# A change to a kernel

A Trainium2 kernel in Tile for eight cores. Each change is traced through the code before it is run; then its result is given, and at the end why.

## The inputs

From the reference program:

~~~python
D_MODEL = 1024
BATCH = 1
SEQ = 512
DEPTH = 2
CHUNK = 64
Q_BLOCK = 128
N_MIXERS = 2
ATTN_HEADS = 8
ATTN_HEAD_DIM = 64
ATTN_WIDTH = ATTN_HEADS * 2 * ATTN_HEAD_DIM
ROPE_DIM = ATTN_HEAD_DIM // 4
ROPE_THETA = 500000.0
CONV_WIDTH = 3
CONV_CH = D_MODEL
D_FF = -(-8 * D_MODEL // (3 * 256)) * 256
ALPHA = (2 * DEPTH) ** 0.25
BETA = (8 * DEPTH) ** -0.25
N_ATTN_LAYERS = (DEPTH + 1) // 2
N_CONV_LAYERS = DEPTH // 2
LN_EPS = 1e-5
NEG_INF = -1e30
kernel_name = "hybrid_diffattn_shortconv_deepnorm"
_drawn_inputs = setup_float32
def setup_float32(seed: int = 0) -> dict:
    key = jax.random.key(0)
    ks = jax.random.split(key, 18)
    f32 = jnp.float32
    def nrm(k, shape, scale):
        return jax.random.normal(k, shape, f32) * scale
    NA, NC, Dh = N_ATTN_LAYERS, N_CONV_LAYERS, ATTN_HEAD_DIM
    return {
        'x': nrm(ks[0], (BATCH, SEQ, D_MODEL), 1.0),
        'attn_w_qkv': nrm(ks[1], (NA, D_MODEL, 3 * ATTN_WIDTH), D_MODEL ** -0.5),
        'attn_w_o': nrm(ks[2], (NA, ATTN_WIDTH, D_MODEL), ATTN_WIDTH ** -0.5 * BETA),
        'attn_lambda_q1': nrm(ks[3], (NA, Dh), 0.1),
        'attn_lambda_k1': nrm(ks[4], (NA, Dh), 0.1),
        'attn_lambda_q2': nrm(ks[5], (NA, Dh), 0.1),
        'attn_lambda_k2': nrm(ks[6], (NA, Dh), 0.1),
        'attn_subln_g': 1.0 + nrm(ks[7], (NA, 2 * Dh), 0.02),
        'conv_w_in': nrm(ks[8], (NC, D_MODEL, 3 * CONV_CH), D_MODEL ** -0.5),
        'conv_w': nrm(ks[9], (NC, CONV_WIDTH, CONV_CH), CONV_WIDTH ** -0.5),
        'conv_w_out': nrm(ks[10], (NC, CONV_CH, D_MODEL), CONV_CH ** -0.5 * BETA),
        'ffn_w_gate': nrm(ks[11], (DEPTH, D_MODEL, D_FF), D_MODEL ** -0.5),
        'ffn_w_up': nrm(ks[12], (DEPTH, D_MODEL, D_FF), D_MODEL ** -0.5),
        'ffn_w_down': nrm(ks[13], (DEPTH, D_FF, D_MODEL), D_FF ** -0.5 * BETA),
        'ln1_g': 1.0 + nrm(ks[14], (DEPTH, D_MODEL), 0.02),
        'ln1_b': nrm(ks[15], (DEPTH, D_MODEL), 0.02),
        'ln2_g': 1.0 + nrm(ks[16], (DEPTH, D_MODEL), 0.02),
        'ln2_b': nrm(ks[17], (DEPTH, D_MODEL), 0.02),
    }
def setup_float32(seed=0):
    import zlib
    import numpy as np
    out = dict(_drawn_inputs(seed))
    spreads = {}
    factors = {'attn_lambda_q1': 6.489,
     'attn_lambda_k1': 4.713,
     'attn_lambda_q2': 8.0,
     'attn_subln_g': 8.0}
    for name, (base, spread) in spreads.items():
        noise = np.random.default_rng([zlib.crc32(name.encode()), seed]).standard_normal(out[name].shape)
        drawn = base * np.exp(spread * noise) if base else spread * noise
        out[name] = __import__('jax').numpy.asarray(drawn.astype(out[name].dtype))
    for name, factor in factors.items():
        out[name] = (out[name] * factor).astype(out[name].dtype)
    return out
def setup_inputs():
    return {k: jnp.asarray(v).astype(jnp.bfloat16) for k, v in setup_float32(0).items()}
~~~

## The kernel

This version passes the check below.

~~~python
import math
from contextlib import ExitStack
import ml_dtypes
import numpy as np
import concourse.bass as bass
from concourse import mybir
A8 = ("core_a", "core_b", "hbm")
BF = mybir.dt.bfloat16
F32 = mybir.dt.float32
I32 = mybir.dt.int32
ACT = mybir.ActivationFunctionType
ALU = mybir.AluOpType
AX = mybir.AxisListType
ALPHA = 4.0 ** 0.25
EPS = 1e-5
LAM_INIT = 0.2
GROUPS = [list(range(8))]
def input_shard_spec():
    return {
        "attn_w_o": (None, A8, None),
        "conv_w": (None, None, A8),
        "conv_w_out": (None, A8, None),
        "ffn_w_gate": (None, None, A8),
        "ffn_w_up": (None, None, A8),
        "ffn_w_down": (None, A8, None),
    }
def _consts():
    ident = np.eye(128, dtype=np.float32)
    p = np.arange(128)
    avg = ((p[:, None] % 32) == (p[None, :] % 32)).astype(np.float32) * (1.0 / 1024)
    pos = np.arange(512, dtype=np.float32)
    inv = np.float32(500000.0) ** (-np.arange(0, 16, 2, dtype=np.float32) / np.float32(16))
    ang = pos[:, None] * inv[None, :]
    c, s = np.cos(ang), np.sin(ang)
    ct = np.concatenate([c, c], -1).reshape(4, 128, 1, 16)
    st = np.concatenate([-s, s], -1).reshape(4, 128, 1, 16)
    ct = np.broadcast_to(ct, (4, 128, 4, 16)).transpose(1, 0, 2, 3).reshape(128, 256)
    st = np.broadcast_to(st, (4, 128, 4, 16)).transpose(1, 0, 2, 3).reshape(128, 256)
    u = np.zeros((128, 128), np.float32)
    v = np.zeros((128, 128), np.float32)
    for r in (0, 64):
        u[r, :64] = 1.0
        v[r, 64:] = -1e30
    f32c = np.concatenate([ident, avg, ct, st], 1).astype(np.float32)
    bfc = np.concatenate([ident, u, v], 1).astype(ml_dtypes.bfloat16)
    return np.ascontiguousarray(f32c), np.ascontiguousarray(bfc)
def kernel(tc, ins, outs):
    nc = tc.nc
    x = ins["x"]
    out = outs[0]
    f32c, bfc = _consts()
    f32d = nc.inline_tensor(f32c, name="cf32")
    bfd = nc.inline_tensor(bfc, name="cbf16")
    pid = nc.sync.partition_id()
    with ExitStack() as es:
        P1 = es.enter_context(tc.sbuf_pool(name="p1", bufs=1))
        W2 = es.enter_context(tc.sbuf_pool(name="w2", bufs=2))
        W4 = es.enter_context(tc.sbuf_pool(name="w4", bufs=4))
        PB = es.enter_context(tc.tile_pool(name="pb", bufs=4, space=bass.MemoryType.PSUM))
        PM = es.enter_context(tc.tile_pool(name="pm", bufs=2, space=bass.MemoryType.PSUM))
        PS = es.enter_context(tc.tile_pool(name="ps", bufs=2, space=bass.MemoryType.PSUM))
        nc.scalar.preload_act_table_set("natural_log_exp_and_others")
        cb = P1.tile([128, 384], BF, name="cb")
        cf = P1.tile([128, 768], F32, name="cf")
        xt = [P1.tile([128, 1024], BF, name=f"x{i}") for i in range(4)]
        wq = P1.tile([128, 8, 384], BF, name="wq")
        wqv = ins["attn_w_qkv"][0].rearrange("(k p) (j h f) -> p k j h f", p=128, j=3, h=8)
        def load_qkv(h):
            for j in range(3):
                nc.sync.dma_start(out=wq[:, 4 * h:4 * h + 4, j * 128:(j + 1) * 128], in_=wqv[:, 4 * h:4 * h + 4, j, bass.ds(pid, 1), :].rearrange("p k h f -> p k (h f)"))
        nc.sync.dma_start(out=xt[0][:], in_=x[0, 0:128, :])
        nc.scalar.dma_start(out=cb[:], in_=bfd[:, :])
        load_qkv(0)
        nc.scalar.dma_start(out=cf[:], in_=f32d[:, :])
        nc.sync.dma_start(out=xt[1][:], in_=x[0, 128:256, :])
        load_qkv(1)
        for i in (2, 3):
            nc.sync.dma_start(out=xt[i][:], in_=x[0, i * 128:(i + 1) * 128, :])
        idb, um, vm = cb[:, 0:128], cb[:, 128:256], cb[:, 256:384]
        idf, avg = cf[:, 0:128], cf[:, 128:256]
        ctab, stab = cf[:, 256:512], cf[:, 512:768]
        lamv = P1.tile([128, 4, 64], BF, name="lamv")
        for i, n in enumerate(("attn_lambda_q1", "attn_lambda_k1", "attn_lambda_q2", "attn_lambda_k2")):
            nc.gpsimd.dma_start(out=lamv[:, i, :], in_=ins[n][0:1, :].broadcast_to([128, 64]))
        gsub = P1.tile([128, 1], BF, name="gsub")
        nc.gpsimd.dma_start(out=gsub[:], in_=ins["attn_subln_g"].rearrange("o e -> e o"))
        wo = P1.tile([128, 1024], BF, name="wo")
        nc.sync.dma_start(out=wo[:], in_=ins["attn_w_o"][0])
        xown = x[0].rearrange("(t r j) (q c) -> t r q j c", t=2, r=8, j=32, q=4)
        res0 = []
        for t in range(2):
            r = P1.tile([128, 256], BF, name=f"res0_{t}")
            nc.sync.dma_start(out=r[:], in_=xown[t, bass.ds(pid, 1)].rearrange("r q j c -> (r q) j c"))
            res0.append(r)
        gt, bt = {}, {}
        def load_gb():
            for nm in ("ln1", "ln2"):
                for kind, d in (("g", gt), ("b", bt)):
                    for l in range(2):
                        tl = P1.tile([128, 256], BF, name=f"{nm}{kind}{l}")
                        src = ins[f"{nm}_{kind}"][l].rearrange("(q o c) -> q o c", q=4, o=1)
                        nc.sync.dma_start(out=tl[:], in_=src.broadcast_to([4, 32, 256]))
                        d[nm, l] = tl[:]
        wg, wu, wd = [], [], []
        def load_ffn(l):
            g = P1.tile([128, 8, 352], BF, name=f"wg{l}")
            u = P1.tile([128, 8, 352], BF, name=f"wu{l}")
            d = P1.tile([128, 3, 1024], BF, name=f"wd{l}")
            for h in range(2):
                nc.sync.dma_start(out=g[:, 4 * h:4 * h + 4], in_=ins["ffn_w_gate"][l].rearrange("(k p) f -> p k f", p=128)[:, 4 * h:4 * h + 4])
                nc.sync.dma_start(out=u[:, 4 * h:4 * h + 4], in_=ins["ffn_w_up"][l].rearrange("(k p) f -> p k f", p=128)[:, 4 * h:4 * h + 4])
            for k in range(2):
                nc.sync.dma_start(out=d[:, k], in_=ins["ffn_w_down"][l, k * 128:(k + 1) * 128, :])
            nc.sync.dma_start(out=d[0:96, 2], in_=ins["ffn_w_down"][l, 256:352, :])
            wg.append(g), wu.append(u), wd.append(d)
        load_ffn(0)
        load_gb()
        wi = P1.tile([128, 8, 384], BF, name="wi")
        wiv = ins["conv_w_in"][0].rearrange("(k p) (j h f) -> p k j h f", p=128, j=3, h=8)
        for j in range(3):
            nc.sync.dma_start(out=wi[:, :, j * 128:(j + 1) * 128], in_=wiv[:, :, j, bass.ds(pid, 1), :].rearrange("p k h f -> p k (h f)"))
        wc = P1.tile([128, 3], BF, name="wc")
        nc.sync.dma_start(out=wc[:], in_=ins["conv_w"][0].rearrange("j c -> c j"))
        wco = P1.tile([128, 1024], BF, name="wco")
        nc.sync.dma_start(out=wco[:], in_=ins["conv_w_out"][0])
        load_ffn(1)
        lp = P1.tile([128, 2, 64], F32, name="lp")
        nc.vector.tensor_mul(lp[:], lamv[:, 0::2, :], lamv[:, 1::2, :])
        ls = P1.tile([128, 2], F32, name="ls")
        nc.vector.tensor_reduce(ls[:], lp[:], axis=AX.X, op=ALU.add)
        le = P1.tile([128, 2], F32, name="le")
        nc.scalar.activation(le[:], ls[:], ACT.Exp)
        nlam = P1.tile([128, 1], F32, name="nlam")
        nc.vector.scalar_tensor_tensor(nlam[:], le[:, 1:2], -LAM_INIT, le[:, 0:1], op0=ALU.add, op1=ALU.subtract)
        gs8 = P1.tile([128, 1], F32, name="gs8")
        nc.vector.tensor_scalar_mul(gs8[:], gsub[:], 1.0 - LAM_INIT)
        wcf = P1.tile([128, 3], F32, name="wcf")
        nc.vector.tensor_copy(wcf[:], wc[:])
        epst = P1.tile([128, 1], F32, name="epst")
        nc.vector.memset(epst[:], EPS)
        ub = P1.tile([128, 514], F32, name="ub")
        nc.vector.memset(ub[:, 0:2], 0.0)
        def nat(ap):
            return ap.rearrange("p (r s a) -> p r s a", r=8, s=2)
        def perm(ap):
            return ap.rearrange("p (s r a) -> p r s a", s=2, r=8)
        xT0 = P1.tile([128, 8, 512], BF, name="xT0")
        qkT = P1.tile([128, 2, 512], BF, name="qkT")
        qkv = [P1.tile([128, 384], BF, name=f"qkv{i}") for i in range(4)]
        def qkv_tile(ti):
            pt = PM.tile([128, 8, 128], BF, name="pm")
            for k in range(8):
                nc.tensor.transpose(pt[:, k, :], xt[ti][:, k * 128:(k + 1) * 128], idb)
            sl = slice(ti * 128, (ti + 1) * 128)
            nc.vector.tensor_copy(xT0[:, 0:4, sl], pt[:, 0:4, :])
            nc.scalar.copy(xT0[:, 4:8, sl], pt[:, 4:8, :])
            pq = PB.tile([128, 384], F32, name="pb")
            for k in range(8):
                nc.tensor.matmul(pq[:], xT0[:, k, sl], wq[:, k, :], start=(k == 0), stop=(k == 7))
            o = qkv[ti]
            nc.scalar.copy(o[:], pq[:])
            pv = pq[:, 0:256].rearrange("p (g d) -> p g d", g=4)
            cs = ctab[:, ti * 64:(ti + 1) * 64].rearrange("p (g d) -> p g d", g=4)
            sn = stab[:, ti * 64:(ti + 1) * 64].rearrange("p (g d) -> p g d", g=4)
            t1 = W2.tile([128, 4, 16], F32, name="rt1")
            t2 = W2.tile([128, 4, 16], F32, name="rt2")
            nc.vector.tensor_mul(t1[:], pv[:, :, 0:16], cs)
            nc.vector.tensor_mul(t2[:, :, 0:8], pv[:, :, 8:16], sn[:, :, 0:8])
            nc.vector.tensor_mul(t2[:, :, 8:16], pv[:, :, 0:8], sn[:, :, 8:16])
            nc.vector.tensor_add(o[:, 0:256].rearrange("p (g d) -> p g d", g=4)[:, :, 0:16], t1[:], t2[:])
            pk = PS.tile([128, 2, 128], BF, name="ps")
            for j in range(2):
                nc.tensor.transpose(pk[:, j, :], o[:, j * 128:(j + 1) * 128], idb)
            nc.vector.tensor_copy(qkT[:, :, sl], pk[:])
        oT = [P1.tile([128, 256], BF, name=f"oT{t}") for t in range(2)]
        def attn_q(ti):
            n = (ti + 1) * 128
            sl = slice(ti * 128, (ti + 1) * 128)
            mx = W2.tile([128, 2], F32, name="mx")
            ss = W2.tile([128, 2], F32, name="ss")
            sc = []
            for c in range(2):
                cp = slice(c * 64, (c + 1) * 64)
                ps = PB.tile([128, 512], F32, name="pb")
                nc.tensor.matmul(ps[:, n - 128:n], qkT[cp, 0, sl], qkT[cp, 1, n - 128:n], start=True, stop=False)
                nc.tensor.matmul(ps[:, n - 128:n], um[cp, :], vm[cp, :], start=False, stop=True)
                if n > 128:
                    nc.tensor.matmul(ps[:, 0:n - 128], qkT[cp, 0, sl], qkT[cp, 1, 0:n - 128], start=True, stop=True)
                nc.vector.reduce_max(mx[:, c:c + 1], ps[:, 0:n], axis=AX.X)
                sc.append(ps)
            nm = W2.tile([128, 2], F32, name="nm")
            nc.vector.tensor_scalar_mul(nm[:], mx[:], -0.125)
            es_ = []
            for c in range(2):
                e = W2.tile([128, 512], BF, name=f"e{c}")
                nc.scalar.activation(e[:, 0:n], sc[c][:, 0:n], ACT.Exp, bias=nm[:, c:c + 1], scale=0.125, accum_out=ss[:, c:c + 1])
                es_.append(e)
            cc = W2.tile([128, 1], F32, name="ccf")
            nc.vector.reciprocal(cc[:], ss[:, 1:2])
            cf2 = W2.tile([128, 1], F32, name="ccf2")
            nc.vector.tensor_scalar(cf2[:], ss[:, 0:1], cc[:], nlam[:], ALU.mult, ALU.mult)
            a = W2.tile([128, 512], BF, name="am")
            nc.vector.scalar_tensor_tensor(a[:, 0:n], es_[1][:, 0:n], cf2[:], es_[0][:, 0:n], op0=ALU.mult, op1=ALU.add)
            pt = PM.tile([128, 4, 128], BF, name="pm")
            for b in range(ti + 1):
                nc.tensor.transpose(pt[:, b, :], a[:, b * 128:(b + 1) * 128], idb)
            aT = W2.tile([128, 4, 128], BF, name="aT")
            nc.scalar.copy(aT[:, 0:ti + 1, :], pt[:, 0:ti + 1, :])
            po = PS.tile([128, 128], F32, name="ps")
            for b in range(ti + 1):
                nc.tensor.matmul(po[:], aT[:, b, :], qkv[b][:, 256:384], start=(b == 0), stop=(b == ti))
            sq = W2.tile([128, 128], BF, name="sq")
            s2 = W2.tile([128, 1], F32, name="s2")
            nc.scalar.activation(sq[:], po[:], ACT.Square, accum_out=s2[:])
            ev = W2.tile([128, 1], F32, name="ev")
            nc.vector.tensor_scalar(ev[:], ss[:, 0:1], ss[:, 0:1], EPS, ALU.mult, ALU.mult)
            vv = W2.tile([128, 1], F32, name="vv")
            nc.vector.tensor_scalar(vv[:], s2[:], 1.0 / 128, ev[:], ALU.mult, ALU.add)
            rr = W2.tile([128, 1], F32, name="rr")
            nc.scalar.activation(vv[:], vv[:], ACT.Ln)
            nc.scalar.activation(rr[:], vv[:], ACT.Exp, scale=-0.5)
            on = W2.tile([128, 128], BF, name="on")
            nc.vector.tensor_scalar_mul(on[:], po[:], rr[:])
            pT = PS.tile([128, 128], BF, name="ps")
            nc.tensor.transpose(pT[:], on[:], idb)
            r0 = (ti % 2) * 4
            nc.scalar.mul(perm(oT[ti // 2][:])[:, r0:r0 + 4], pT[:].rearrange("p (r s a) -> p r s a", r=4, s=2), gs8[:])
        evac_flip = [0]
        def evac(dst, src):
            evac_flip[0] ^= 1
            if evac_flip[0]:
                nc.vector.tensor_copy(dst, src)
            else:
                nc.scalar.copy(dst, src)
        def project(t, lhs, w, nk, kp):
            pb = W2.tile([128, 4, 2, 256], BF, name=f"pbuf{t}")
            for s in range(2):
                for h in range(2):
                    ps = PB.tile([128, 512], F32, name="pb")
                    for k in range(nk):
                        nc.tensor.matmul(ps[:], lhs(k)[0:kp(k), s * 128:(s + 1) * 128], w(k)[0:kp(k), h * 512:(h + 1) * 512], start=(k == 0), stop=(k == nk - 1))
                    evac(pb[:, 2 * h:2 * h + 2, s, :], ps[:].rearrange("p (q c) -> p q c", q=2))
            return pb
        def ar_ln(t, pb, res, key, last=False):
            rc = W2.tile([128, 8, 256], BF, name=f"rc{t}")
            with tc.collective(replica_groups=GROUPS, shared_outs=[rc[:]], sems=1, stream=f"s{t}") as cc:
                inc = cc.remote_dma_broadcast_einops(
                    rc[:], pb[:].rearrange("p q s c -> p (q s) c"), remote_sem=cc.sems[0],
                    rearrange="R (S a) b c -> S (b a) R c", sizes={"a": 16})
                cc.wait_inc(cc.sems[0], inc, acquire=[rc[:]])
            sm = PS.tile([128, 256], F32, name="ps")
            for r in range(8):
                nc.tensor.matmul(sm[:], idb, rc[:, r, :], start=(r == 0), stop=(r == 7))
            xx = W2.tile([128, 256], F32, name=f"xx{t}")
            mv = W2.tile([128, 2], F32, name=f"mv{t}")
            nc.vector.scalar_tensor_tensor(xx[:], res[:], ALPHA, sm[:], op0=ALU.mult, op1=ALU.add, accum_out=mv[:, 0:1])
            sq = W2.tile([128, 256], BF, name=f"sqx{t}")
            nc.scalar.activation(sq[:], xx[:], ACT.Square, accum_out=mv[:, 1:2])
            mm = PS.tile([128, 2], F32, name="ps")
            nc.tensor.matmul(mm[:], avg, mv[:], start=True, stop=True)
            nb = W2.tile([128, 2], F32, name=f"nb{t}")
            nc.vector.tensor_copy(nb[:, 0:1], mm[:, 0:1])
            nc.vector.scalar_tensor_tensor(nb[:, 1:2], mm[:, 0:1], nb[:, 0:1], epst[:], op0=ALU.mult, op1=ALU.subtract, reverse1=True)
            rs = W2.tile([128, 2], F32, name=f"rs{t}")
            nc.scalar.activation(rs[:, 0:1], mm[:, 1:2], ACT.Ln, bias=nb[:, 1:2])
            nc.scalar.activation(rs[:, 1:2], rs[:, 0:1], ACT.Exp, scale=-0.5)
            tt = W2.tile([128, 256], F32, name=f"tt{t}")
            nc.vector.scalar_tensor_tensor(tt[:], xx[:], nb[:, 0:1], gt[key], op0=ALU.subtract, op1=ALU.mult)
            if last:
                h = W2.tile([128, 256], BF, name=f"hl{t}")
            else:
                h = W2.tile([128, 256], F32, name=f"h{t}")
            nc.vector.scalar_tensor_tensor(h[:], tt[:], rs[:, 1:2], bt[key], op0=ALU.mult, op1=ALU.add)
            if last:
                fin = W2.tile([128, 8, 256], BF, name=f"fin{t}")
                with tc.collective(replica_groups=GROUPS, shared_outs=[fin[:]], sems=1, stream=f"s{t}") as cc:
                    inc = cc.remote_dma_broadcast_einops(fin[:], h[:], remote_sem=cc.sems[0], repeat="R p f -> S p R f")
                    cc.wait_inc(cc.sems[0], inc, acquire=[fin[:]])
                ov = out[0].rearrange("(t r j) (q c) -> t q j r c", t=2, r=8, j=32, q=4)
                for q in range(4):
                    eng = nc.sync if q % 2 == 0 else nc.scalar
                    eng.dma_start(out=ov[t, q], in_=fin[q * 32:(q + 1) * 32, :, :])
                return None, None
            pT = PS.tile([128, 2, 128], F32, name="ps")
            for b in range(2):
                nc.tensor.transpose(pT[:, b, :], h[:, b * 128:(b + 1) * 128], idf)
            xs = W2.tile([128, 4, 2, 32], BF, name=f"xs{t}")
            nc.vector.tensor_copy(xs[:], pT[:].rearrange("p b (q f) -> p q b f", q=4))
            xg = W2.tile([128, 8, 256], BF, name=f"xg{t}")
            with tc.collective(replica_groups=GROUPS, shared_outs=[xg[:]], sems=1, stream=f"s{t}") as cc:
                inc = cc.remote_dma_broadcast_einops(xg[:], xs[:].rearrange("p q b f -> p (q b f)"), remote_sem=cc.sems[0], repeat="R p f -> S p R f")
                cc.wait_inc(cc.sems[0], inc, acquire=[xg[:]])
            xv = xg[:].rearrange("p r (k j) -> p k r j", k=8)
            return h, xv
        def ffn(t, l, xv):
            hT = W2.tile([128, 3, 256], BF, name=f"hT{t}")
            for fb in range(3):
                m = 128 if fb < 2 else 96
                fs = slice(fb * 128, fb * 128 + m)
                pg = PM.tile([128, 2, 256], F32, name="pm")
                for j, w in enumerate((wg[l], wu[l])):
                    for k in range(8):
                        nc.tensor.matmul(pg[0:m, j, :], w[:, k, fs], xv[:, k], start=(k == 0), stop=(k == 7))
                sg = W2.tile([128, 256], F32, name="sg")
                sp = W2.tile([128, 256], F32, name="sp")
                nc.scalar.activation(sg[0:m], pg[0:m, 0, :], ACT.Exp, scale=-1.0)
                nc.vector.tensor_scalar(sg[0:m], sg[0:m], 1e30, 1.0, ALU.min, ALU.add)
                nc.scalar.activation(sp[0:m], sg[0:m], ACT.Ln)
                sr = W2.tile([128, 256], F32, name="sr")
                nc.scalar.activation(sr[0:m], sp[0:m], ACT.Exp, scale=-1.0)
                s2 = W2.tile([128, 256], F32, name="sgu")
                nc.vector.tensor_mul(s2[0:m], sr[0:m], pg[0:m, 0, :])
                nc.vector.tensor_mul(perm(hT[0:m, fb, :]), nat(s2[0:m]), nat(pg[0:m, 1, :]))
            return project(t, lambda k: hT[:, k, :], lambda k: wd[l][:, k, :], 3, lambda k: 128 if k < 2 else 96)
        def conv(t, xv):
            pc = PM.tile([128, 2, 256], F32, name="pm")
            for j in (1, 2):
                for k in range(8):
                    nc.tensor.matmul(pc[:, j - 1, :], wi[:, k, j * 128:(j + 1) * 128], xv[:, k], start=(k == 0), stop=(k == 7))
            pbt = PM.tile([128, 256], F32, name="pm")
            for k in range(8):
                nc.tensor.matmul(pbt[:], wi[:, k, 0:128], xv[:, k], start=(k == 0), stop=(k == 7))
            cs = W2.tile([128, 256], F32, name="cs")
            nc.scalar.copy(cs[:], pc[:, 0, :])
            o = t * 256
            nc.vector.tensor_mul(ub[:, o + 2:o + 258], cs[:], pc[:, 1, :])
            y = W2.tile([128, 256], F32, name="yc")
            nc.vector.tensor_scalar_mul(y[:], ub[:, o + 2:o + 258], wcf[:, 2:3])
            y1 = W2.tile([128, 256], F32, name="yc1")
            nc.vector.scalar_tensor_tensor(y1[:], ub[:, o + 1:o + 257], wcf[:, 1:2], y[:], op0=ALU.mult, op1=ALU.add)
            y2 = W2.tile([128, 256], F32, name="yc2")
            nc.vector.scalar_tensor_tensor(y2[:], ub[:, o:o + 256], wcf[:, 0:1], y1[:], op0=ALU.mult, op1=ALU.add)
            yb = W2.tile([128, 256], BF, name=f"yb{t}")
            nc.vector.tensor_mul(perm(yb[:]), nat(y2[:]), nat(pbt[:]))
            return project(t, lambda k: yb[:], lambda k: wco[:], 1, lambda k: 128)
        one = lambda k: 128
        pbs = [None, None]
        for t in range(2):
            qkv_tile(2 * t)
            qkv_tile(2 * t + 1)
            attn_q(2 * t)
            attn_q(2 * t + 1)
            pbs[t] = project(t, lambda k, t=t: oT[t][:], lambda k: wo[:], 1, one)
        with tc.manual_schedule(engines={mybir.EngineType.Pool}):
            res = list(res0)
            for stage, key in (("ffn0", ("ln1", 0)), ("conv", ("ln2", 0)), ("ffn1", ("ln1", 1)), ("end", ("ln2", 1))):
                for t in range(2):
                    h, xv = ar_ln(t, pbs[t], res[t], key, last=(stage == "end"))
                    res[t] = h
                    if stage == "conv":
                        pbs[t] = conv(t, xv)
                    elif stage != "end":
                        pbs[t] = ffn(t, int(stage[-1]), xv)
~~~

## The check

Each version is built for the chip and then run in the instruction-level simulator with its race detector on. The run must end, and the outputs must be finite and agree with the reference within bounds. A version can fail by a data race, a semaphore race, a deadlock, NaN or inf, wrong values, a read of memory that it has not written, or a refusal by the build. The simulator fills memory that was never written with NaN and refuses most reads of bytes that still belong to an earlier tile. Tile gives a tile its slot at its first write; tiles of one tag take their slots in the order in which the code first writes them, while other ready work may be reordered; a deadlock over slots is found when the kernel is built. The race detector takes semaphore waits and drains, with what follows from them, as order. Queue order serves between TensorE's matmuls and transposes, except in the row-tile case below; on another engine it does not order a compute instruction's write after an earlier compute instruction's read, whatever the distance. It also counts as data races, when nothing orders them, two engines on one PSUM bank and 32-partition quadrant, reads included; two matmuls from different row tiles of one tiling mode into one bank and quadrant; and two Pool instructions in which different Q7 cores both read or both write the same 16 partitions, the cores being counted from each operand's start partition. A wait on an engine's compute instruction covers its earlier compute instructions. Most reads of SBUF or PSUM bytes last written under another tensor's name are refused, padding included.

## Change 1, to the kernel above

~~~diff
--- before.py
+++ after.py
@@ -59,7 +59,7 @@
         PB = es.enter_context(tc.tile_pool(name="pb", bufs=4, space=bass.MemoryType.PSUM))
         PM = es.enter_context(tc.tile_pool(name="pm", bufs=2, space=bass.MemoryType.PSUM))
         PS = es.enter_context(tc.tile_pool(name="ps", bufs=2, space=bass.MemoryType.PSUM))
-        nc.scalar.preload_act_table_set("natural_log_exp_and_others")
+        nc.scalar.preload_act_table_set("exp_and_others")
         cb = P1.tile([128, 384], BF, name="cb")
         cf = P1.tile([128, 768], F32, name="cf")
         xt = [P1.tile([128, 1024], BF, name=f"x{i}") for i in range(4)]
@@ -124,6 +124,7 @@
         wco = P1.tile([128, 1024], BF, name="wco")
         nc.sync.dma_start(out=wco[:], in_=ins["conv_w_out"][0])
         load_ffn(1)
+        tc_ms = es.enter_context(tc.manual_schedule(engines={mybir.EngineType.Pool, mybir.EngineType.PE, mybir.EngineType.DVE, mybir.EngineType.Activation}))
         lp = P1.tile([128, 2, 64], F32, name="lp")
         nc.vector.tensor_mul(lp[:], lamv[:, 0::2, :], lamv[:, 1::2, :])
         ls = P1.tile([128, 2], F32, name="ls")
@@ -135,10 +136,12 @@
         gs8 = P1.tile([128, 1], F32, name="gs8")
         nc.vector.tensor_scalar_mul(gs8[:], gsub[:], 1.0 - LAM_INIT)
         wcf = P1.tile([128, 3], F32, name="wcf")
-        nc.vector.tensor_copy(wcf[:], wc[:])
         epst = P1.tile([128, 1], F32, name="epst")
         nc.vector.memset(epst[:], EPS)
-        ub = P1.tile([128, 514], F32, name="ub")
+        mhalf = P1.tile([128, 1], F32, name="mhalf")
+        nc.vector.memset(mhalf[:], -0.5)
+        dg = P1.tile([128, 3, 128], BF, name="dg")
+        ub = P1.tile([128, 514], BF, name="ub")
         nc.vector.memset(ub[:, 0:2], 0.0)
         def nat(ap):
             return ap.rearrange("p (r s a) -> p r s a", r=8, s=2)
@@ -147,13 +150,15 @@
         xT0 = P1.tile([128, 8, 512], BF, name="xT0")
         qkT = P1.tile([128, 2, 512], BF, name="qkT")
         qkv = [P1.tile([128, 384], BF, name=f"qkv{i}") for i in range(4)]
-        def qkv_tile(ti):
+        def q_x(ti):
             pt = PM.tile([128, 8, 128], BF, name="pm")
             for k in range(8):
                 nc.tensor.transpose(pt[:, k, :], xt[ti][:, k * 128:(k + 1) * 128], idb)
             sl = slice(ti * 128, (ti + 1) * 128)
             nc.vector.tensor_copy(xT0[:, 0:4, sl], pt[:, 0:4, :])
             nc.scalar.copy(xT0[:, 4:8, sl], pt[:, 4:8, :])
+        def q_w(ti):
+            sl = slice(ti * 128, (ti + 1) * 128)
             pq = PB.tile([128, 384], F32, name="pb")
             for k in range(8):
                 nc.tensor.matmul(pq[:], xT0[:, k, sl], wq[:, k, :], start=(k == 0), stop=(k == 7))
@@ -168,86 +173,110 @@
             nc.vector.tensor_mul(t2[:, :, 0:8], pv[:, :, 8:16], sn[:, :, 0:8])
             nc.vector.tensor_mul(t2[:, :, 8:16], pv[:, :, 0:8], sn[:, :, 8:16])
             nc.vector.tensor_add(o[:, 0:256].rearrange("p (g d) -> p g d", g=4)[:, :, 0:16], t1[:], t2[:])
+        def q_t(ti):
+            sl = slice(ti * 128, (ti + 1) * 128)
             pk = PS.tile([128, 2, 128], BF, name="ps")
             for j in range(2):
-                nc.tensor.transpose(pk[:, j, :], o[:, j * 128:(j + 1) * 128], idb)
+                nc.tensor.transpose(pk[:, j, :], qkv[ti][:, j * 128:(j + 1) * 128], idb)
             nc.vector.tensor_copy(qkT[:, :, sl], pk[:])
         oT = [P1.tile([128, 256], BF, name=f"oT{t}") for t in range(2)]
-        def attn_q(ti):
-            n = (ti + 1) * 128
-            sl = slice(ti * 128, (ti + 1) * 128)
-            mx = W2.tile([128, 2], F32, name="mx")
-            ss = W2.tile([128, 2], F32, name="ss")
-            sc = []
-            for c in range(2):
-                cp = slice(c * 64, (c + 1) * 64)
-                ps = PB.tile([128, 512], F32, name="pb")
-                nc.tensor.matmul(ps[:, n - 128:n], qkT[cp, 0, sl], qkT[cp, 1, n - 128:n], start=True, stop=False)
-                nc.tensor.matmul(ps[:, n - 128:n], um[cp, :], vm[cp, :], start=False, stop=True)
-                if n > 128:
-                    nc.tensor.matmul(ps[:, 0:n - 128], qkT[cp, 0, sl], qkT[cp, 1, 0:n - 128], start=True, stop=True)
-                nc.vector.reduce_max(mx[:, c:c + 1], ps[:, 0:n], axis=AX.X)
-                sc.append(ps)
-            nm = W2.tile([128, 2], F32, name="nm")
-            nc.vector.tensor_scalar_mul(nm[:], mx[:], -0.125)
-            es_ = []
-            for c in range(2):
-                e = W2.tile([128, 512], BF, name=f"e{c}")
-                nc.scalar.activation(e[:, 0:n], sc[c][:, 0:n], ACT.Exp, bias=nm[:, c:c + 1], scale=0.125, accum_out=ss[:, c:c + 1])
-                es_.append(e)
-            cc = W2.tile([128, 1], F32, name="ccf")
-            nc.vector.reciprocal(cc[:], ss[:, 1:2])
-            cf2 = W2.tile([128, 1], F32, name="ccf2")
-            nc.vector.tensor_scalar(cf2[:], ss[:, 0:1], cc[:], nlam[:], ALU.mult, ALU.mult)
-            a = W2.tile([128, 512], BF, name="am")
-            nc.vector.scalar_tensor_tensor(a[:, 0:n], es_[1][:, 0:n], cf2[:], es_[0][:, 0:n], op0=ALU.mult, op1=ALU.add)
-            pt = PM.tile([128, 4, 128], BF, name="pm")
-            for b in range(ti + 1):
-                nc.tensor.transpose(pt[:, b, :], a[:, b * 128:(b + 1) * 128], idb)
-            aT = W2.tile([128, 4, 128], BF, name="aT")
-            nc.scalar.copy(aT[:, 0:ti + 1, :], pt[:, 0:ti + 1, :])
-            po = PS.tile([128, 128], F32, name="ps")
-            for b in range(ti + 1):
-                nc.tensor.matmul(po[:], aT[:, b, :], qkv[b][:, 256:384], start=(b == 0), stop=(b == ti))
-            sq = W2.tile([128, 128], BF, name="sq")
-            s2 = W2.tile([128, 1], F32, name="s2")
-            nc.scalar.activation(sq[:], po[:], ACT.Square, accum_out=s2[:])
-            ev = W2.tile([128, 1], F32, name="ev")
-            nc.vector.tensor_scalar(ev[:], ss[:, 0:1], ss[:, 0:1], EPS, ALU.mult, ALU.mult)
-            vv = W2.tile([128, 1], F32, name="vv")
-            nc.vector.tensor_scalar(vv[:], s2[:], 1.0 / 128, ev[:], ALU.mult, ALU.add)
-            rr = W2.tile([128, 1], F32, name="rr")
-            nc.scalar.activation(vv[:], vv[:], ACT.Ln)
-            nc.scalar.activation(rr[:], vv[:], ACT.Exp, scale=-0.5)
-            on = W2.tile([128, 128], BF, name="on")
-            nc.vector.tensor_scalar_mul(on[:], po[:], rr[:])
-            pT = PS.tile([128, 128], BF, name="ps")
-            nc.tensor.transpose(pT[:], on[:], idb)
-            r0 = (ti % 2) * 4
-            nc.scalar.mul(perm(oT[ti // 2][:])[:, r0:r0 + 4], pT[:].rearrange("p (r s a) -> p r s a", r=4, s=2), gs8[:])
+        class QT:
+            def __init__(self, ti):
+                self.ti, self.n = ti, (ti + 1) * 128
+                self.sl = slice(ti * 128, (ti + 1) * 128)
+            def S(self):
+                n, sl = self.n, self.sl
+                mx = W2.tile([128, 2], F32, name="mx")
+                self.sc = []
+                for c in range(2):
+                    cp = slice(c * 64, (c + 1) * 64)
+                    ps = PB.tile([128, 512], F32, name="pb")
+                    nc.tensor.matmul(ps[:, n - 128:n], qkT[cp, 0, sl], qkT[cp, 1, n - 128:n], start=True, stop=False)
+                    nc.tensor.matmul(ps[:, n - 128:n], um[cp, :], vm[cp, :], start=False, stop=True)
+                    if n > 128:
+                        nc.tensor.matmul(ps[:, 0:n - 128], qkT[cp, 0, sl], qkT[cp, 1, 0:n - 128], start=True, stop=True)
+                    nc.vector.reduce_max(mx[:, c:c + 1], ps[:, 0:n], axis=AX.X)
+                    self.sc.append(ps)
+                self.nm = W2.tile([128, 2], F32, name="nm")
+                nc.vector.tensor_scalar_mul(self.nm[:], mx[:], -0.125)
+            def E(self):
+                n = self.n
+                self.ss = ss = W2.tile([128, 2], F32, name="ss")
+                es_ = []
+                for c in range(2):
+                    e = W2.tile([128, 512], BF, name=f"e{c}")
+                    nc.scalar.activation(e[:, 0:n], self.sc[c][:, 0:n], ACT.Exp, bias=self.nm[:, c:c + 1], scale=0.125, accum_out=ss[:, c:c + 1])
+                    es_.append(e)
+                cc = W2.tile([128, 1], F32, name="ccf")
+                nc.vector.reciprocal(cc[:], ss[:, 1:2])
+                cf2 = W2.tile([128, 1], F32, name="ccf2")
+                nc.vector.tensor_scalar(cf2[:], ss[:, 0:1], cc[:], nlam[:], ALU.mult, ALU.mult)
+                self.a = a = W2.tile([128, 512], BF, name="am")
+                nc.vector.scalar_tensor_tensor(a[:, 0:n], es_[1][:, 0:n], cf2[:], es_[0][:, 0:n], op0=ALU.mult, op1=ALU.add)
+                self.ev = W2.tile([128, 1], F32, name="ev")
+                nc.vector.tensor_scalar(self.ev[:], ss[:, 0:1], ss[:, 0:1], EPS, ALU.mult, ALU.mult)
+            def T(self):
+                ti = self.ti
+                pt = PM.tile([128, 4, 128], BF, name="pm")
+                for b in range(ti + 1):
+                    nc.tensor.transpose(pt[:, b, :], self.a[:, b * 128:(b + 1) * 128], idb)
+                self.aT = W2.tile([128, 4, 128], BF, name="aT")
+                nc.scalar.copy(self.aT[:, 0:ti + 1, :], pt[:, 0:ti + 1, :])
+            def V(self):
+                ti = self.ti
+                self.po = po = PS.tile([128, 128], F32, name="ps")
+                for b in range(ti + 1):
+                    nc.tensor.matmul(po[:], self.aT[:, b, :], qkv[b][:, 256:384], start=(b == 0), stop=(b == ti))
+                sq = W2.tile([128, 128], BF, name="sq")
+                s2 = W2.tile([128, 1], F32, name="s2")
+                nc.scalar.activation(sq[:], po[:], ACT.Square, accum_out=s2[:])
+                vv = W2.tile([128, 1], F32, name="vv")
+                nc.vector.tensor_scalar(vv[:], s2[:], 1.0 / 128, self.ev[:], ALU.mult, ALU.add)
+                self.rr = W2.tile([128, 1], F32, name="rr")
+                nc.gpsimd.tensor_tensor(self.rr[:], vv[:], mhalf[:], op=ALU.pow)
+            def O(self):
+                ti = self.ti
+                on = W2.tile([128, 128], BF, name="on")
+                nc.vector.tensor_scalar_mul(on[:], self.po[:], self.rr[:])
+                pT = PS.tile([128, 128], BF, name="ps")
+                nc.tensor.transpose(pT[:], on[:], idb)
+                r0 = (ti % 2) * 4
+                nc.scalar.mul(perm(oT[ti // 2][:])[:, r0:r0 + 4], pT[:].rearrange("p (r s a) -> p r s a", r=4, s=2), gs8[:])
         evac_flip = [0]
-        def evac(dst, src):
+        def evac(dst, src, scale):
             evac_flip[0] ^= 1
             if evac_flip[0]:
-                nc.vector.tensor_copy(dst, src)
+                if scale == 1.0:
+                    nc.vector.tensor_copy(dst, src)
+                else:
+                    nc.vector.tensor_scalar_mul(dst, src, scale)
             else:
-                nc.scalar.copy(dst, src)
-        def project(t, lhs, w, nk, kp):
+                if scale == 1.0:
+                    nc.scalar.copy(dst, src)
+                else:
+                    nc.scalar.mul(dst, src, scale)
+        pbs = [None, None]
+        def project(t, lhs, w, nk, kp, scale=1.0):
             pb = W2.tile([128, 4, 2, 256], BF, name=f"pbuf{t}")
+            pbs[t] = pb
             for s in range(2):
                 for h in range(2):
                     ps = PB.tile([128, 512], F32, name="pb")
                     for k in range(nk):
                         nc.tensor.matmul(ps[:], lhs(k)[0:kp(k), s * 128:(s + 1) * 128], w(k)[0:kp(k), h * 512:(h + 1) * 512], start=(k == 0), stop=(k == nk - 1))
-                    evac(pb[:, 2 * h:2 * h + 2, s, :], ps[:].rearrange("p (q c) -> p q c", q=2))
-            return pb
-        def ar_ln(t, pb, res, key, last=False):
+                    evac(pb[:, 2 * h:2 * h + 2, s, :], ps[:].rearrange("p (q c) -> p q c", q=2), scale)
+                    yield
+        hs = list(res0)
+        xvs = [None, None]
+        def ar_ln(t, key, last=False):
+            pb, res = pbs[t], hs[t]
             rc = W2.tile([128, 8, 256], BF, name=f"rc{t}")
             with tc.collective(replica_groups=GROUPS, shared_outs=[rc[:]], sems=1, stream=f"s{t}") as cc:
                 inc = cc.remote_dma_broadcast_einops(
                     rc[:], pb[:].rearrange("p q s c -> p (q s) c"), remote_sem=cc.sems[0],
                     rearrange="R (S a) b c -> S (b a) R c", sizes={"a": 16})
                 cc.wait_inc(cc.sems[0], inc, acquire=[rc[:]])
+            yield
             sm = PS.tile([128, 256], F32, name="ps")
             for r in range(8):
                 nc.tensor.matmul(sm[:], idb, rc[:, r, :], start=(r == 0), stop=(r == 7))
@@ -256,21 +285,25 @@
             nc.vector.scalar_tensor_tensor(xx[:], res[:], ALPHA, sm[:], op0=ALU.mult, op1=ALU.add, accum_out=mv[:, 0:1])
             sq = W2.tile([128, 256], BF, name=f"sqx{t}")
             nc.scalar.activation(sq[:], xx[:], ACT.Square, accum_out=mv[:, 1:2])
+            yield
             mm = PS.tile([128, 2], F32, name="ps")
             nc.tensor.matmul(mm[:], avg, mv[:], start=True, stop=True)
             nb = W2.tile([128, 2], F32, name=f"nb{t}")
             nc.vector.tensor_copy(nb[:, 0:1], mm[:, 0:1])
             nc.vector.scalar_tensor_tensor(nb[:, 1:2], mm[:, 0:1], nb[:, 0:1], epst[:], op0=ALU.mult, op1=ALU.subtract, reverse1=True)
-            rs = W2.tile([128, 2], F32, name=f"rs{t}")
-            nc.scalar.activation(rs[:, 0:1], mm[:, 1:2], ACT.Ln, bias=nb[:, 1:2])
-            nc.scalar.activation(rs[:, 1:2], rs[:, 0:1], ACT.Exp, scale=-0.5)
+            va = W2.tile([128, 1], F32, name=f"va{t}")
+            nc.vector.tensor_scalar_add(va[:], mm[:, 1:2], nb[:, 1:2])
+            rs = W2.tile([128, 1], F32, name=f"rs{t}")
+            nc.gpsimd.tensor_tensor(rs[:], va[:], mhalf[:], op=ALU.pow)
             tt = W2.tile([128, 256], F32, name=f"tt{t}")
             nc.vector.scalar_tensor_tensor(tt[:], xx[:], nb[:, 0:1], gt[key], op0=ALU.subtract, op1=ALU.mult)
+            yield
             if last:
                 h = W2.tile([128, 256], BF, name=f"hl{t}")
             else:
                 h = W2.tile([128, 256], F32, name=f"h{t}")
-            nc.vector.scalar_tensor_tensor(h[:], tt[:], rs[:, 1:2], bt[key], op0=ALU.mult, op1=ALU.add)
+            hs[t] = h
+            nc.vector.scalar_tensor_tensor(h[:], tt[:], rs[:], bt[key], op0=ALU.mult, op1=ALU.add)
             if last:
                 fin = W2.tile([128, 8, 256], BF, name=f"fin{t}")
                 with tc.collective(replica_groups=GROUPS, shared_outs=[fin[:]], sems=1, stream=f"s{t}") as cc:
@@ -280,7 +313,7 @@
                 for q in range(4):
                     eng = nc.sync if q % 2 == 0 else nc.scalar
                     eng.dma_start(out=ov[t, q], in_=fin[q * 32:(q + 1) * 32, :, :])
-                return None, None
+                return
             pT = PS.tile([128, 2, 128], F32, name="ps")
             for b in range(2):
                 nc.tensor.transpose(pT[:, b, :], h[:, b * 128:(b + 1) * 128], idf)
@@ -290,9 +323,9 @@
             with tc.collective(replica_groups=GROUPS, shared_outs=[xg[:]], sems=1, stream=f"s{t}") as cc:
                 inc = cc.remote_dma_broadcast_einops(xg[:], xs[:].rearrange("p q b f -> p (q b f)"), remote_sem=cc.sems[0], repeat="R p f -> S p R f")
                 cc.wait_inc(cc.sems[0], inc, acquire=[xg[:]])
-            xv = xg[:].rearrange("p r (k j) -> p k r j", k=8)
-            return h, xv
-        def ffn(t, l, xv):
+            xvs[t] = xg[:].rearrange("p r (k j) -> p k r j", k=8)
+        def ffn(t, l):
+            xv = xvs[t]
             hT = W2.tile([128, 3, 256], BF, name=f"hT{t}")
             for fb in range(3):
                 m = 128 if fb < 2 else 96
@@ -301,53 +334,92 @@
                 for j, w in enumerate((wg[l], wu[l])):
                     for k in range(8):
                         nc.tensor.matmul(pg[0:m, j, :], w[:, k, fs], xv[:, k], start=(k == 0), stop=(k == 7))
-                sg = W2.tile([128, 256], F32, name="sg")
-                sp = W2.tile([128, 256], F32, name="sp")
-                nc.scalar.activation(sg[0:m], pg[0:m, 0, :], ACT.Exp, scale=-1.0)
-                nc.vector.tensor_scalar(sg[0:m], sg[0:m], 1e30, 1.0, ALU.min, ALU.add)
-                nc.scalar.activation(sp[0:m], sg[0:m], ACT.Ln)
-                sr = W2.tile([128, 256], F32, name="sr")
-                nc.scalar.activation(sr[0:m], sp[0:m], ACT.Exp, scale=-1.0)
-                s2 = W2.tile([128, 256], F32, name="sgu")
-                nc.vector.tensor_mul(s2[0:m], sr[0:m], pg[0:m, 0, :])
-                nc.vector.tensor_mul(perm(hT[0:m, fb, :]), nat(s2[0:m]), nat(pg[0:m, 1, :]))
-            return project(t, lambda k: hT[:, k, :], lambda k: wd[l][:, k, :], 3, lambda k: 128 if k < 2 else 96)
-        def conv(t, xv):
+                    if j == 0:
+                        th = W2.tile([128, 256], F32, name="sg")
+                        nc.scalar.activation(th[0:m], pg[0:m, 0, :], ACT.Tanh, scale=0.5)
+                        s2 = W2.tile([128, 256], F32, name="sgu")
+                        nc.vector.scalar_tensor_tensor(s2[0:m], th[0:m], 1.0, pg[0:m, 0, :], op0=ALU.add, op1=ALU.mult)
+                    else:
+                        nc.vector.tensor_mul(perm(hT[0:m, fb, :]), nat(s2[0:m]), nat(pg[0:m, 1, :]))
+                    yield
+            yield from project(t, lambda k: hT[:, k, :], lambda k: wd[l][:, k, :], 3, lambda k: 128 if k < 2 else 96, 0.5)
+        def conv(t):
+            xv = xvs[t]
             pc = PM.tile([128, 2, 256], F32, name="pm")
             for j in (1, 2):
                 for k in range(8):
                     nc.tensor.matmul(pc[:, j - 1, :], wi[:, k, j * 128:(j + 1) * 128], xv[:, k], start=(k == 0), stop=(k == 7))
+                if j == 1:
+                    cs = W2.tile([128, 256], F32, name="cs")
+                    nc.scalar.copy(cs[:], pc[:, 0, :])
+                yield
+            o = t * 256
+            nc.vector.tensor_mul(ub[:, o + 2:o + 258], cs[:], pc[:, 1, :])
             pbt = PM.tile([128, 256], F32, name="pm")
             for k in range(8):
                 nc.tensor.matmul(pbt[:], wi[:, k, 0:128], xv[:, k], start=(k == 0), stop=(k == 7))
-            cs = W2.tile([128, 256], F32, name="cs")
-            nc.scalar.copy(cs[:], pc[:, 0, :])
-            o = t * 256
-            nc.vector.tensor_mul(ub[:, o + 2:o + 258], cs[:], pc[:, 1, :])
-            y = W2.tile([128, 256], F32, name="yc")
-            nc.vector.tensor_scalar_mul(y[:], ub[:, o + 2:o + 258], wcf[:, 2:3])
-            y1 = W2.tile([128, 256], F32, name="yc1")
-            nc.vector.scalar_tensor_tensor(y1[:], ub[:, o + 1:o + 257], wcf[:, 1:2], y[:], op0=ALU.mult, op1=ALU.add)
-            y2 = W2.tile([128, 256], F32, name="yc2")
-            nc.vector.scalar_tensor_tensor(y2[:], ub[:, o:o + 256], wcf[:, 0:1], y1[:], op0=ALU.mult, op1=ALU.add)
+            bs = W2.tile([128, 256], F32, name="bs")
+            nc.scalar.copy(bs[:], pbt[:])
+            py = PB.tile([128, 256], F32, name="pb")
+            for j in range(3):
+                nc.tensor.matmul(py[:], dg[:, j, :], ub[:, o + j:o + j + 256], start=(j == 0), stop=(j == 2))
             yb = W2.tile([128, 256], BF, name=f"yb{t}")
-            nc.vector.tensor_mul(perm(yb[:]), nat(y2[:]), nat(pbt[:]))
-            return project(t, lambda k: yb[:], lambda k: wco[:], 1, lambda k: 128)
+            nc.vector.tensor_mul(perm(yb[:]), nat(bs[:]), nat(py[:]))
+            yield
+            yield from project(t, lambda k: yb[:], lambda k: wco[:], 1, lambda k: 128)
         one = lambda k: 128
-        pbs = [None, None]
-        for t in range(2):
-            qkv_tile(2 * t)
-            qkv_tile(2 * t + 1)
-            attn_q(2 * t)
-            attn_q(2 * t + 1)
-            pbs[t] = project(t, lambda k, t=t: oT[t][:], lambda k: wo[:], 1, one)
-        with tc.manual_schedule(engines={mybir.EngineType.Pool}):
-            res = list(res0)
-            for stage, key in (("ffn0", ("ln1", 0)), ("conv", ("ln2", 0)), ("ffn1", ("ln1", 1)), ("end", ("ln2", 1))):
-                for t in range(2):
-                    h, xv = ar_ln(t, pbs[t], res[t], key, last=(stage == "end"))
-                    res[t] = h
-                    if stage == "conv":
-                        pbs[t] = conv(t, xv)
-                    elif stage != "end":
-                        pbs[t] = ffn(t, int(stage[-1]), xv)
+        def drive(main, side, at):
+            i = 0
+            for _ in main:
+                i += 1
+                for _k in range(at.count(i)):
+                    next(side, None)
+            for _ in side:
+                pass
+        def run(g):
+            for _ in g:
+                pass
+        def attn_head():
+            q = [QT(i) for i in range(4)]
+            q_x(0), q_x(1), q_w(0), q_w(1), q_t(0), q_t(1)
+            q[0].S(), q[0].E()
+            q[1].S(), q[1].E()
+            q_x(2)
+            q[0].T(), q_x(3), q[1].T()
+            q[0].V(), q_w(2), q[1].V()
+            q[0].O(), q_w(3), q[1].O()
+            q_t(2), q_t(3)
+            run(project(0, lambda k: oT[0][:], lambda k: wo[:], 1, one))
+            return q
+        def attn_tail(q):
+            q[2].S(), q[2].E()
+            yield
+            q[3].S(), q[3].E()
+            yield
+            q[2].T(), q[3].T()
+            yield
+            q[2].V(), q[3].V()
+            yield
+            q[2].O(), q[3].O()
+            yield
+            yield from project(1, lambda k: oT[1][:], lambda k: wo[:], 1, one)
+        qt = attn_head()
+        nc.vector.tensor_copy(wcf[:], wc[:])
+        for j in range(3):
+            nc.vector.tensor_scalar_mul(dg[:, j, :], idb, wcf[:, j:j + 1])
+        sideA = ar_ln(0, ("ln1", 0))
+        next(sideA)
+        drive(attn_tail(qt), sideA, [3, 4, 5])
+        FF = [2, 5, 6]
+        CV = [2, 7, 7]
+        for stage, key in (("ffn0", ("ln2", 0)), ("conv", ("ln1", 1)), ("ffn1", ("ln2", 1))):
+            mk = (lambda t: conv(t)) if stage == "conv" else (lambda t: ffn(t, int(stage[-1])))
+            pkey = {"ffn0": ("ln1", 0), "conv": ("ln2", 0), "ffn1": ("ln1", 1)}[stage]
+            at = CV if stage == "conv" else FF
+            sideB = ar_ln(1, pkey)
+            next(sideB)
+            drive(mk(0), sideB, at)
+            sideA = ar_ln(0, key, last=(stage == "ffn1"))
+            next(sideA)
+            drive(mk(1), sideA, at)
+        run(ar_ln(1, ("ln2", 1), last=True))
~~~

### Trace

1. The diff, hunk by hunk.
- The preloaded table set becomes `exp_and_others`.
- `tc.manual_schedule` for Pool, PE, DVE and Activation is entered on `es`, so it covers everything after `load_ffn(1)`.
- The `wcf` copy moves below. `mhalf` [128,1] and `dg` [128,3,128] BF are new; `ub` becomes BF.
- `qkv_tile` splits into `q_x` (tag pm), `q_w` (tag pb) and `q_t` (tag ps).
- `attn_q` becomes class `QT`: S (pb), E, T (pm), V (ps), O (ps). A GpSimd pow replaces Ln and Exp.
- `evac` takes a scale; `project` becomes a generator and fills `pbs`.
- `ar_ln` becomes a generator with three yields, over three ps tiles `sm`, `mm`, `pT`. New `va`; `rs` shrinks to one column.
- `ffn` uses Tanh with a 0.5 scale in the projection. `conv` uses matmuls on `dg` into a pb tile `py`.
- `drive`, `attn_head`, `attn_tail` and the stage loop interleave one half's compute with the other half's `ar_ln`.

2. Tables. The functions left are Exp, Tanh, Square and plain copies or multiplies. The Trainium skill's ScalarE page lists tanh in `exp_and_others`, and loads are in any case placed before an activation that needs one. No Ln remains. That closes the table question.

3. Is the silu algebra right? `s2 = (tanh(g/2)+1)*g` equals 2·g·sigmoid(g). It is multiplied by up into `hT`, and `project(..., 0.5)` halves it at evacuation; both arms of `evac` apply `scale`. The values are right.

4. New names. `mhalf` is set to -0.5 by `nc.vector.memset(mhalf[:], -0.5)` before any pow. `dg[:, j, :]` is written for j=0,1,2 from `idb` and `wcf`, after `tensor_copy(wcf[:], wc[:])`, and first read in `conv`. `ub` columns 0:2 are zeroed; conv(0) writes 2:258 and its three taps read 0:256, 1:257, 2:258. conv(1) writes 258:514 and reads 256:512 up to 258:514, all written. The pow operands `vv`, `va`, `mhalf`, `rr`, `rs` are SBUF tiles, so GpSimd touches no PSUM. `s2*po` in `conv` became `bs` times `py`, with one PSUM operand.

5. PSUM total: PB 4, PM 2, PS 2 make 8 banks, as many as a partition has. Every PS tile is named "ps", so `pk`, `po`, `pT`, `sm` and `mm` share two slots. With fixed engine order, the order of these tiles needs counting.

6. Head. `q_t(0), q_t(1)` write two `pk` tiles, each freed by its copy into `qkT`. V0 takes one slot for `po0` and V1 the other for `po1`; `q_w(2)` between them uses pb. Then O0 issues `on` from `po0` on DVE before the transpose that first writes `pT0`. `po0` has no later reader, so its slot frees and `pT0` gets it. O1 does the same with `po1`. `q_t(2)` follows the `scalar.mul` that reads `pT0`. The head never has a third live ps tile whose predecessor's last reader comes later.

7. Tail: which side step lands where? `next(sideA)` runs the collective up to the first yield. `drive(attn_tail(qt), sideA, [3, 4, 5])` counts the main yields: 1 after S2,E2; 2 after S3,E3; 3 after T2,T3; 4 after V2,V3; 5 after O2,O3. So the code emits: T2,T3; then side step one (`sm`, `xx`, Square); V2,V3; then side step two (`mm`, `nb`, `va`, `rs`, `tt`); O2,O3; then side step three.

8. The ps slots in that order. First writes come in code order: `sm`, `po2`, `po3`, `mm`, `pT2`, `pT3`. `sm` takes slot A; its only reader is the `scalar_tensor_tensor` into `xx`. `po2` takes slot B. `po3` waits for `xx` and takes slot A, which is fine because `xx` comes earlier in the code.

9. Where does `mm` go? It needs the slot of `po2` or of `po3`. The readers of `po2` are the Square in V2 and `nc.vector.tensor_scalar_mul(on[:], self.po[:], self.rr[:])` in O2. The readers of `po3` are the Square in V3 and the same line in O3. Both `on` writes are emitted after side step two. So `matmul(mm[:], avg, mv[:])` waits for the `on` of q2 at the earliest.

10. Can that `on` go first? It is a DVE instruction and DVE is named in the `manual_schedule` opened before all this, which is taken from its name and argument to keep the listed engines in code order; its body is not printed. On DVE, `tensor_copy(nb[:, 0:1], mm[:, 0:1])` stands before `on` of q2. That copy waits for the `mm` matmul, the matmul waits for `po2`'s release, and the release waits for `on`. The circle is matmul `mm` → `on` (q2) → `nb` copy → matmul `mm`.

11. Does a data path break the circle? `rr` for q2 and q3 is on Pool from V, already emitted, so `on` lacks no data; only its DVE place holds it. A tile release depends on all accessors of the tile, so `po2` cannot be given up after Square alone. Nor can `pT2` help, since it comes after `mm`. No other pool serves `mm`: it is `PS.tile([128, 2], F32, name="ps")`.

12. Later stages, briefly. `ffn` and `conv` use pm and pb only, so side tiles `sm`, `mm`, `pT` have both ps slots to themselves, each read soon after its write. PM in `conv`: `pc` and `pbt` are two tiles; the next call's `pc` waits for readers that come earlier. PB in the tail: S2 and S3 take four tiles, freed by the Exps in E2 and E3. The remainder of `side` is drained in `drive`, so `xvs` and `hs` are set before use. `pbs[t]` is set as `project` begins and read by `ar_ln` after the generator has ended.

13. Weighing. The one finding is the slot circle over tag ps in the tail: three tiles `po2`, `po3`, `mm` live over two slots, with the releasing readers after the waiter on a fixed DVE order. It does not depend on timing and the builder finds slot deadlocks before any run. The residual doubt is the unseen meaning of `manual_schedule`: if DVE could still advance `on`, the circle would open. The forecast is a deadlock found at build.

Verdict before the run: it deadlocks (chance of passing: 8 in 100).

### Result

The version deadlocked.

~~~text
concourse.bass_interp.DeadlockException: Deadlock detected!
Tile ps_556 (needed by I-557, InstMatmult from kernel.py::290) is waiting for a slot of tag 'ps' (without tag= or offset=, a tile's tag is its name) of pool 'ps' (bufs=2); all of that tag's slots are held by ps_533, ps_544.
If the tiles on a line above must be live at the same time, raise bufs= for their tag or give some of them another tag.
Core 0, ins I-559, InstTensorCopy from kernel.py::292 deadlocked waiting for instruction I-557, InstMatmult from kernel.py::290 to complete in instruction I-559
Core 0, ins I-560, InstTensorScalarPtr from kernel.py::293 deadlocked waiting for instruction I-557, InstMatmult from kernel.py::290 to complete in instruction I-560
Core 0, ins I-560, InstTensorScalarPtr from kernel.py::293 deadlocked waiting for instruction I-559, InstTensorCopy from kernel.py::292 to complete in instruction I-560
Core 0, ins I-562, InstTensorScalarPtr from kernel.py::295 deadlocked waiting for instruction I-560, InstTensorScalarPtr from kernel.py::293 to complete in instruction I-562
Core 0, ins I-562, InstTensorScalarPtr from kernel.py::295 deadlocked waiting for instruction I-557, InstMatmult from kernel.py::290 to complete in instruction I-562
Core 0, ins I-564, InstTensorTensor from kernel.py::297 deadlocked waiting for instruction I-562, InstTensorScalarPtr from kernel.py::295 to complete in instruction I-564
Core 0, ins I-566, InstTensorScalarPtr from kernel.py::299 deadlocked waiting for instruction I-559, InstTensorCopy from kernel.py::292 to complete in instruction I-566
Core 0, ins I-566, InstTensorScalarPtr from kernel.py::299 deadlocked waiting for instruction I-562, InstTensorScalarPtr from kernel.py::295 to start in instruction I-566
Core 0, ins I-568, InstTensorScalarPtr from kernel.py::240 deadlocked waiting for instruction I-566, InstTensorScalarPtr from kernel.py::299 to start in instruction I-568
Core 0, ins I-570, InstMatmult from kernels/tile_own_ad
~~~

## Trying a fix

Steps 9 and 10 found it. `ps_556` is `mm`; holders `ps_533` and `ps_544` are `po2` and `po3`. I-559 is the `nb` copy, I-566 is `tt`, and I-568 (kernel.py::240) is the `on` write kept behind it. Side step two must follow O2 and O3.

~~~diff
--- before.py
+++ after.py
@@ -410,5 +410,5 @@
         sideA = ar_ln(0, ("ln1", 0))
         next(sideA)
-        drive(attn_tail(qt), sideA, [3, 4, 5])
+        drive(attn_tail(qt), sideA, [3, 5, 5])
         FF = [2, 5, 6]
         CV = [2, 7, 7]
~~~

The first writes of tag ps become `sm`, `po2`, `po3`, `pT2`, `pT3`, `mm`, then the side `pT`. Each takes a slot whose last reader stands earlier in the code, so no circle is left. No tile or byte is added. The later drives put no main tile on ps. What remains is a fault hidden behind the deadlock, in the Pool pow, the BF `ub` or a collective under the fixed order; none shows in the code, so passing is likely. Chance of passing: 87 in 100.

The patched version passed the check.

The run confirms that with `[3, 5, 5]` the build gets through and the check passes; the patched version was not run on a chip. The patch cures the fault: the last readers of `po2` and `po3` now stand before `mm`. It gives up one overlap, side step two between V and O; step one still runs between T and V, and the other drives keep their places. The try's "Side step two must follow O2 and O3" is stricter than the rule: emitted before V2 and V3, `mm` would also have its last reader, the `va` line, ahead of the `po` tile that reuses its slot. That order was not run.

## Why change 1 failed

The rule that decides the case: under a fixed engine order, a tile may wait only for a slot whose last reader can issue without it. It follows from the listed engines, `bufs=2` and the message, whose DVE instructions wait for earlier ones to start. In the kernel before the change, `attn_q` read `po` before any `ar_ln` tile was emitted, and only Pool was fixed in order. A deadlock over slots is found when the kernel is built, so nothing reaches a chip.

The trace in hindsight. The forecast was right. Steps 8 to 10 decided it, and they hold. Step 4 has one false name: "`s2*po` in `conv` became `bs` times `py`"; the old line multiplied `nat(y2[:])` by `nat(pbt[:])`. Step 12's "`ffn` and `conv` use pm and pb only" holds for the PSUM tiles of the printed lines. The result settles the doubt kept in steps 10 and 13: with `manual_schedule` on DVE, an instruction waits for an earlier one of its engine to start, so `on` could not go ahead. That reading rested on the name and argument, its body not being printed. The patched version passed, so no second fault stood behind the first in this check.

To carry over. When generators are interleaved under a fixed engine order, list each pool tag's first writes in emitted order and check that the last reader of the slot each tile must reuse can issue without that tile, by data and by the order of its engine. A last reader emitted after the new tile needs this check most: it closes a circle when it stands, on a fixed engine, behind an instruction that needs the new tile. Here three tiles live at once shared a tag of two slots.
